# The end of the down projection: how the last output tile is summed and added to h, and how the final norm's row is spread over the partitions

A Trainium2 kernel in raw Bass, reviewed for correctness before it was run.

## The reference

~~~python
import math
import jax, jax.numpy as jnp
from jax import lax
import numpy as np
D_MODEL = 2048
BATCH = 1
SEQ = 256
DEPTH = 1
D_INNER_A = 3 * D_MODEL // 2
HEAD_DIM_A = 64
N_HEADS_A = D_INNER_A // HEAD_DIM_A
N_GROUPS_A = 8
HEADS_PER_GROUP = N_HEADS_A // N_GROUPS_A
D_STATE_A = 128
CONV_A = 4
CHUNK = 256
CONV_DIM_A = D_INNER_A + 2 * N_GROUPS_A * D_STATE_A
D_S5 = D_MODEL // 2
S5_GROUP = 16
N_GROUPS_S5 = D_S5 // S5_GROUP
S5_STATE = 64
D_FF = 256 * ((8 * D_MODEL // 3 + 255) // 256)
CONV_FFN = 3
EPS = 1e-6
DT_MIN = 1e-3
DT_MAX = 1e-1
EIG_MAX = -1e-4
IN_COLS = D_INNER_A + CONV_DIM_A + N_HEADS_A + D_S5 + 2 * D_MODEL
kernel_name = "hybrid_ssd_s5_gated_convffn"
def rmsnorm(x, w):
    xf = x.astype(jnp.float32)
    xf = xf * lax.rsqrt(jnp.mean(xf * xf, axis=-1, keepdims=True) + EPS)
    return xf.astype(x.dtype) * w
def causal_dwconv(x, w, b):
    k = w.shape[0]
    y = lax.conv_general_dilated(
        x, w[:, None, :].astype(x.dtype), window_strides=(1,), padding=[(k - 1, 0)],
        dimension_numbers=("NWC", "WIO", "NWC"), feature_group_count=x.shape[-1])
    return y + b
def segsum(a):
    t = a.shape[-1]
    ar = jnp.broadcast_to(a[..., :, None], a.shape + (t,))
    strict = jnp.tril(jnp.ones((t, t), dtype=bool), k=-1)
    cs = jnp.cumsum(jnp.where(strict, ar, 0.0), axis=-2)
    incl = jnp.tril(jnp.ones((t, t), dtype=bool), k=0)
    return jnp.where(incl, cs, -jnp.inf)
def ssd_chunked(xh, da, bm, cm):
    b, seqlen = xh.shape[:2]
    nc = -(-seqlen // CHUNK)
    pad = nc * CHUNK - seqlen
    if pad:
        xh = jnp.pad(xh, ((0, 0), (0, pad), (0, 0), (0, 0), (0, 0)))
        da = jnp.pad(da, ((0, 0), (0, pad), (0, 0), (0, 0)))
        bm = jnp.pad(bm, ((0, 0), (0, pad), (0, 0), (0, 0)))
        cm = jnp.pad(cm, ((0, 0), (0, pad), (0, 0), (0, 0)))
    X = xh.reshape(b, nc, CHUNK, N_GROUPS_A, HEADS_PER_GROUP, HEAD_DIM_A)
    A = da.reshape(b, nc, CHUNK, N_GROUPS_A, HEADS_PER_GROUP).transpose(0, 3, 4, 1, 2)
    Bc = bm.reshape(b, nc, CHUNK, N_GROUPS_A, D_STATE_A)
    Cc = cm.reshape(b, nc, CHUNK, N_GROUPS_A, D_STATE_A)
    a_cs = jnp.cumsum(A, axis=-1)
    decay_in = jnp.exp(segsum(A))
    cb = jnp.einsum("bclgn,bcsgn->bgcls", Cc, Bc)
    y_diag = jnp.einsum("bgcls,bgrcls,bcsgrp->bclgrp", cb, decay_in, X)
    decay_states = jnp.exp(a_cs[..., -1:] - a_cs)
    states = jnp.einsum("bclgn,bgrcl,bclgrp->bcgrpn", Bc, decay_states, X)
    states = jnp.concatenate([jnp.zeros_like(states[:, :1]), states], axis=1)
    chunk_decay = jnp.exp(segsum(jnp.pad(a_cs[..., -1], ((0, 0), (0, 0), (0, 0), (1, 0)))))
    new_states = jnp.einsum("bgrzc,bcgrpn->bzgrpn", chunk_decay, states)
    states = new_states[:, :-1]
    y_off = jnp.einsum("bclgn,bcgrpn,bgrcl->bclgrp", Cc, states, jnp.exp(a_cs))
    y = (y_diag + y_off).reshape(b, nc * CHUNK, N_GROUPS_A, HEADS_PER_GROUP, HEAD_DIM_A)
    return y[:, :seqlen]
def mamba2_mixer(z, xbc, dt_raw, conv_w, conv_b, dt_bias, a_log, d_skip, norm_w, w_proj):
    b, seqlen, _ = z.shape
    f32 = jnp.float32
    xbc = jax.nn.silu(causal_dwconv(xbc, conv_w, conv_b))
    gn = N_GROUPS_A * D_STATE_A
    xs, bm, cm = jnp.split(xbc, [D_INNER_A, D_INNER_A + gn], axis=-1)
    dt = jax.nn.softplus(dt_raw.astype(f32) + dt_bias.astype(f32))
    a = -jnp.exp(a_log.astype(f32))
    dt_g = dt.reshape(b, seqlen, N_GROUPS_A, HEADS_PER_GROUP)
    xh = xs.astype(f32).reshape(b, seqlen, N_GROUPS_A, HEADS_PER_GROUP, HEAD_DIM_A)
    y = ssd_chunked(xh * dt_g[..., None],
                    dt_g * a.reshape(N_GROUPS_A, HEADS_PER_GROUP),
                    bm.astype(f32).reshape(b, seqlen, N_GROUPS_A, D_STATE_A),
                    cm.astype(f32).reshape(b, seqlen, N_GROUPS_A, D_STATE_A))
    y = y + d_skip.astype(f32).reshape(N_GROUPS_A, HEADS_PER_GROUP)[:, :, None] * xh
    y = y.reshape(b, seqlen, D_INNER_A) * jax.nn.silu(z.astype(f32))
    yg = y.reshape(b, seqlen, N_GROUPS_A, D_INNER_A // N_GROUPS_A)
    yg = yg * lax.rsqrt(jnp.mean(yg * yg, axis=-1, keepdims=True) + EPS)
    y = yg.reshape(b, seqlen, D_INNER_A).astype(z.dtype) * norm_w
    return y @ w_proj
def _lin_rec(e1, e2):
    a1, b1 = e1
    a2, b2 = e2
    return a1 * a2, a2 * b1 + b2
def s5_mixer(u, lam_re, lam_im, log_dt, b_re, b_im, c_re, c_im, d_skip, w_glu):
    b, seqlen, _ = u.shape
    f32 = jnp.float32
    ug = u.astype(f32).reshape(b, seqlen, N_GROUPS_S5, S5_GROUP)
    lam = lax.complex(jnp.minimum(lam_re.astype(f32), EIG_MAX), lam_im.astype(f32))
    dt = jnp.exp(log_dt.astype(f32))[:, None]
    lam_bar = jnp.exp(lam * dt)
    bmat = lax.complex(b_re.astype(f32), b_im.astype(f32))
    cmat = lax.complex(c_re.astype(f32), c_im.astype(f32))
    b_bar = ((lam_bar - 1.0) / lam)[..., None] * bmat
    bu = jnp.einsum("gpc,blgc->blgp", b_bar, ug.astype(jnp.complex64))
    a_el = jnp.broadcast_to(lam_bar, bu.shape)
    _, states = lax.associative_scan(_lin_rec, (a_el, bu), axis=1)
    y = jnp.einsum("gcp,blgp->blgc", cmat, states).real + d_skip.astype(f32).reshape(N_GROUPS_S5, S5_GROUP) * ug
    y = jax.nn.gelu(y.reshape(b, seqlen, D_S5)).astype(u.dtype)
    val, gate = jnp.split(y @ w_glu, 2, axis=-1)
    return val * jax.nn.sigmoid(gate)
def conv_glu_ffn(hn, w_up, conv_w, conv_b, w_down):
    up = causal_dwconv(hn @ w_up, conv_w, conv_b)
    gate, val = jnp.split(up, 2, axis=-1)
    return (jax.nn.silu(gate) * val) @ w_down
def setup_inputs(seed: int = 0) -> dict:
    key = jax.random.key(seed)
    ks = jax.random.split(key, 28)
    f32 = jnp.float32
    L = DEPTH
    def nrm(k, shape, scale):
        return jax.random.normal(k, shape, f32) * scale
    log_lo, log_hi = math.log(DT_MIN), math.log(DT_MAX)
    dt0 = jnp.exp(jax.random.uniform(ks[6], (L, N_HEADS_A), f32, log_lo, log_hi))
    dt_bias = dt0 + jnp.log(-jnp.expm1(-dt0))
    lam_im0 = math.pi * jnp.arange(S5_STATE, dtype=f32)
    return {
        "x": nrm(ks[0], (BATCH, SEQ, D_MODEL), 1.0),
        "norm_mix_w": 1.0 + nrm(ks[1], (L, D_MODEL), 0.02),
        "w_in": nrm(ks[2], (L, D_MODEL, IN_COLS), D_MODEL ** -0.5),
        "conv_a_w": nrm(ks[3], (L, CONV_A, CONV_DIM_A), CONV_A ** -0.5),
        "conv_a_b": nrm(ks[4], (L, CONV_DIM_A), 0.01),
        "dt_bias": dt_bias,
        "a_log": jnp.log(jax.random.uniform(ks[7], (L, N_HEADS_A), f32, 1.0, 16.0)),
        "d_a": 1.0 + nrm(ks[8], (L, N_HEADS_A), 0.02),
        "norm_a_w": 1.0 + nrm(ks[9], (L, D_INNER_A), 0.02),
        "w_proj_a": nrm(ks[10], (L, D_INNER_A, D_MODEL), D_INNER_A ** -0.5),
        "s5_lam_re": -0.5 + nrm(ks[11], (L, N_GROUPS_S5, S5_STATE), 0.01),
        "s5_lam_im": lam_im0 + nrm(ks[12], (L, N_GROUPS_S5, S5_STATE), 0.01),
        "s5_log_dt": jax.random.uniform(ks[13], (L, N_GROUPS_S5), f32, log_lo, log_hi),
        "s5_b_re": nrm(ks[14], (L, N_GROUPS_S5, S5_STATE, S5_GROUP), (2 * S5_GROUP) ** -0.5),
        "s5_b_im": nrm(ks[15], (L, N_GROUPS_S5, S5_STATE, S5_GROUP), (2 * S5_GROUP) ** -0.5),
        "s5_c_re": nrm(ks[16], (L, N_GROUPS_S5, S5_GROUP, S5_STATE), S5_STATE ** -0.5),
        "s5_c_im": nrm(ks[17], (L, N_GROUPS_S5, S5_GROUP, S5_STATE), S5_STATE ** -0.5),
        "s5_d": nrm(ks[18], (L, D_S5), 1.0),
        "w_s5_glu": nrm(ks[19], (L, D_S5, 2 * D_MODEL), D_S5 ** -0.5),
        "w_out": nrm(ks[20], (L, D_MODEL, D_MODEL), D_MODEL ** -0.5),
        "norm_ffn_w": 1.0 + nrm(ks[21], (L, D_MODEL), 0.02),
        "w_up": nrm(ks[22], (L, D_MODEL, 2 * D_FF), D_MODEL ** -0.5),
        "conv_ffn_w": nrm(ks[23], (L, CONV_FFN, 2 * D_FF), CONV_FFN ** -0.5),
        "conv_ffn_b": nrm(ks[24], (L, 2 * D_FF), 0.01),
        "w_down": nrm(ks[25], (L, D_FF, D_MODEL), D_FF ** -0.5),
        "norm_final_w": 1.0 + nrm(ks[26], (D_MODEL,), 0.02),
    }
def reference(x, norm_mix_w, w_in, conv_a_w, conv_a_b, dt_bias, a_log, d_a, norm_a_w, w_proj_a,
              s5_lam_re, s5_lam_im, s5_log_dt, s5_b_re, s5_b_im, s5_c_re, s5_c_im, s5_d, w_s5_glu,
              w_out, norm_ffn_w, w_up, conv_ffn_w, conv_ffn_b, w_down, norm_final_w):
    sizes = [D_INNER_A, CONV_DIM_A, N_HEADS_A, D_S5, D_MODEL, D_MODEL]
    splits = [int(s) for s in np.cumsum(sizes)[:-1]]
    h = x
    for i in range(DEPTH):
        hn = rmsnorm(h, norm_mix_w[i])
        z, xbc, dt_raw, u, g_a, g_b = jnp.split(hn @ w_in[i], splits, axis=-1)
        y_a = mamba2_mixer(z, xbc, dt_raw, conv_a_w[i], conv_a_b[i], dt_bias[i], a_log[i], d_a[i],
                           norm_a_w[i], w_proj_a[i])
        y_b = s5_mixer(u, s5_lam_re[i], s5_lam_im[i], s5_log_dt[i], s5_b_re[i], s5_b_im[i],
                       s5_c_re[i], s5_c_im[i], s5_d[i], w_s5_glu[i])
        merged = jax.nn.sigmoid(g_a) * y_a + jax.nn.sigmoid(g_b) * y_b
        h = h + merged @ w_out[i]
        hn = rmsnorm(h, norm_ffn_w[i])
        h = h + conv_glu_ffn(hn, w_up[i], conv_ffn_w[i], conv_ffn_b[i], w_down[i])
    return rmsnorm(h, norm_final_w)
_drawn_inputs = setup_inputs
def setup_inputs(seed=0):
    import zlib
    import numpy as np
    out = dict(_drawn_inputs(seed))
    spreads = {}
    factors = {'norm_mix_w': 3.215,
     'conv_a_b': 7.714,
     'd_a': 64.0,
     'norm_a_w': 5.297,
     's5_lam_re': 64.0,
     's5_lam_im': 28.192,
     's5_log_dt': 29.088,
     's5_b_re': 39.352,
     's5_b_im': 39.904,
     's5_c_re': 40.024,
     's5_c_im': 39.776,
     'norm_ffn_w': 4.092,
     'conv_ffn_b': 8.0,
     'norm_final_w': 8.395}
    for name, (base, spread) in spreads.items():
        noise = np.random.default_rng([zlib.crc32(name.encode()), seed]).standard_normal(out[name].shape)
        drawn = base * np.exp(spread * noise) if base else spread * noise
        out[name] = __import__('jax').numpy.asarray(drawn.astype(out[name].dtype))
    for name, factor in factors.items():
        out[name] = (out[name] * factor).astype(out[name].dtype)
    return out
~~~

## The kernel before

This version passed the check below.

Parts that the change does not touch are left out, as marked.

~~~python
import math
from contextlib import ExitStack
import numpy as np
import concourse.bass as bass
from concourse import mybir
F32, F32R, I32 = mybir.dt.float32, mybir.dt.float32r, mybir.dt.int32
ALU, ACTF = mybir.AluOpType, mybir.ActivationFunctionType
ds = bass.ds
P = 128
L = 256
D_MODEL, D_INNER, D_S5, D_FF = 2048, 3072, 1024, 5632
HEADS, GROUPS = 48, 8
HPG = HEADS // GROUPS
HALF = HPG // 2
TPG = D_INNER // GROUPS // P
DT = 64 + HEADS
EPS, EIG_MAX = 1e-6, -1e-4
KT = D_MODEL // P
S5T = 32
RING = 4
UNIT = 4 * 256
ML = L + P
PHASES = {"u0": (1, 4, 1), "u": (3, 4, 3), "zx": (24, 4, 4), "bc": (8, 4, 4), "gate": (16, 4, 2),
          "proj": (8, 6, 2), "glu": (16, 2, 2), "out": (8, 4, 2), "up": (44, 4, 2), "down": (8, 11, 4)}
UNIT0, GROUP0, N_UNITS, N_ALL = {}, {}, 0, 0
for _n, (_g, _q, _b) in PHASES.items():
    UNIT0[_n], GROUP0[_n] = N_UNITS, N_ALL
    N_UNITS, N_ALL = N_UNITS + _g * _q, N_ALL + _g
PARM = {}
# ... lines 30 to 34 left out
N_PARM = _at
PIECES = [(0, 1), (1, 2)] + [(k, k + 2) for k in range(2, KT, 2)]
LOG2E, LN2_HI, LN2_LO = 1.4426950408889634, 0.693359375, -2.12194440054690583e-4
MAGIC = 12582912.0
TWO_PI = 6.2831850
# ... lines 40 to 56 left out
def build_program(nc, a, out):
    ctx = ExitStack()
    with ctx:
        base = nc.sbuf_base + -nc.sbuf_base % 64
        room = nc.sbuf_usable_end - base
        K = 1024
# ... lines 63 to 102 left out
        W = 176 * K
# ... lines 104 to 116 left out
        C = W + 21 * K
# ... lines 118 to 131 left out
        scr = nc.dram_tensor("decay_rows", (HEADS, ML), F32).ap()
        psum = ctx.enter_context(nc.psum_tensor("psum", [P, 8, 512], F32))
        BU = [psum[:, 6:8, 0:L], psum[:, 4:6, L:2 * L]]
        YS5 = psum[:, 5, 0:L]
        CB, XP = psum[:, 4, 0:ML], [psum[:, 5, 0:ML], psum[:, 6, 0:ML]]
        YY = [psum[:, 7, 0:L], psum[:, 7, L:2 * L], psum[:, 4, 0:L]]
        NS, WARM = psum[:, 7, 0:L], psum[:, 6, 0:P]
        DTS = psum[:, 4, 0:L]
        SUM_T, ROOT_T = psum[:, 4:6, 0:1], psum[:, 6, 0:L]
        DTT = psum[:, 5:7, ML:ML + HEADS]
        def sem(name):
            return ctx.enter_context(nc.semaphore(name))
# ... lines 144 to 179 left out
        def col(name, n):
            return parm[:, ds(n + PARM[name], 1)]
        def sums(g, half):
            b = 2 * (g % 2)
            return psum[:, b:b + 2, half * L:half * L + L]
        @block.sync
        def _(sp):
# ... lines 187 to 197 left out
            for name in list(PHASES)[1:]:
                groups, quads, per = PHASES[name]
                if name == "zx":
                    sp.dma_start(parm[:, KT:], a["parm"][:, KT:]).then_inc(parm_rest, 16)
                    sp.dma_start(craw[:, :, :, :], a["s5_c"]).then_inc(c_in, 16)
                    sp.wait_ge(u_ready, 1)
# ... lines 204 to 206 left out
                with sp.Fori(0, groups // per) as i:
                    for j in range(per * quads):
                        n = UNIT0[name] + j
                        sp.wait_ge(lo_ready, i * (per * quads) + (n - RING + 1))
                        first = 4 if name == "u" else 0
                        sp.dma_start(raw[:, n % RING, :],
                                     a["w_" + name][ds(i * (per * quads) + (first + j), 1), :, :]
                                     .rearrange("o p n -> (o p) n")).then_inc(w_in[n % RING], 16)
                        if name == "u" and 2 <= j < 10:
                            if j == 2:
# ... lines 217 to 227 left out
        def _(pool):
            step = Tally(pool, pool_step)
            G = nc.gpsimd
# ... lines 231 to 387 left out
            with pool.Fori(0, GROUPS - 1) as i:
                for half in range(2):
                    pool.wait_ge(y_ready, i * 2 + (half + 1))
                    load_decay(i + 1, half)
            pool.wait_ge(unit_used, UNIT0["out"])
            pool.dma_start(h[:, :, :], a["x"]).then_inc(h_in, 16)
            pool.wait_ge(unit_used, UNIT0["out"] + 4)
            step.done(nc.gpsimd.memset(ident_end[:, :], 0.0))
            nc.gpsimd.affine_select(out=ident_end[:, :], in_=ident_end[:, :], compare_op=ALU.not_equal, fill=1.0,
                                    base=0, pattern=[[-1, P]], channel_multiplier=1).then_inc(ident_ready, 1)
            for n in range(2):
                pool.wait_ge(ns_ready, n + 1)
                pool.wait_ge(sum_ready, GROUP0["out" if n == 0 else "down"])
                nc.gpsimd.memset(sqacc[:, :, :], 0.0).then_inc(sqacc_ready, 1)
                with pool.Fori(0, 8 - n) as i:
# ... lines 403 to 407 left out
        def _(act):
            step = Tally(act, act_step)
            fn = nc.scalar.activation
            def split_hi(n, ahead=0):
                s = n % RING
                act.wait_ge(w_in[s], ahead * (16 // RING) + 16 * (n // RING + 1))
                if n >= RING:
                    act.wait_ge(unit_used, ahead + (n - RING + 1))
                fn(whi[:, s, :], raw[:, s, :], ACTF.Copy).then_inc(hi_ready, 1)
            def take_hsum(g, end, gi=0, ui=0):
                act.wait_ge(unit_used, ui + end)
                if g:
                    act.wait_ge(sum_ready, gi + g)
                fn(hsum[:, :, :], sums(g, 1), ACTF.Copy).then_inc(hsum_ready, 1)
            def root(count, to, nth):
                fn(rs[:, :], NS, ACTF.Ln, bias=EPS, scale=1.0 / count).then_inc(ns_free, 1)
# ... lines 424 to 431 left out
            def weighed_hi(k):
                fn(nw[:, k, 0:L], xin[:, k, :], ACTF.Identity, scale=col("norm_mix", k)).then_inc(xwhi_ready, 1)
            act.dma_start(parm[:, 0:KT], a["parm"][:, 0:KT]).then_inc(parm_in, 16)
            act.wait_ge(const_ready, 1)
            fn(rs[:, 0:1], ones[:, 0:1], ACTF.Copy)
            act.wait_ge(parm_in, 16)
            for c in range(4):
                act.wait_ge(x_in[c], 16)
                for half, done in ((0, half_hi), (1, hi_ready)):
# ... lines 441 to 443 left out
                    w = slice(half * 2 * L, half * 2 * L + 2 * L)
                    fn(whi[:, c, w], raw[:, c, w], ACTF.Copy).then_inc(done, 1)
            for c in range(4):
                squares(c)
# ... lines 448 to 567 left out
            def group_hi(g):
                act.wait_ge(yv_ready, g + 1)
                fn(y_hl[:, ds(g * TPG, TPG), 0:L], zx[:, ds(g * TPG, TPG), 1, :], ACTF.Copy).then_inc(yhi_ready, 1)
            def gate_turn(i, prev, last=False):
                _, per, quads, u0, g0 = phase("gate")
                def hi(j):
# ... lines 574 to 671 left out
            def weighed_h_hi(g):
                act.wait_ge(hw_ready, g + 1)
                act.nop(nofuse=True)
                fn(nw[:, ds(g * 2, 2), 0:L], hw[:, :, :], ACTF.Copy).then_inc(hwhi_ready, 1)
            def residual_phase(name, n, i, r, prev=None, last=False):
                groups, quads, per = PHASES[name]
                u0, g0 = UNIT0[name], GROUP0[name]
# ... lines 679 to 683 left out
                if last and r == per - 1:
                    act.wait_ge(sqacc_ready, 17)
                    for t in range(2):
                        act.wait_ge(late_h, t + 1)
                        fn(sq[:, t, :], h[:, KT - 2 + t, :], ACTF.Square).then_inc(sq_ready, 1)
                        if t == 0:
                            fn(tsum[:, 0, 0:1], ones[:, 0:1], ACTF.Sqrt)
# ... lines 691 to 704 left out
            def ff_hi(g, skip=0):
                act.wait_ge(f_sum, g + 1)
                fn(ff[:, ds(g + skip, 1), 0:L], tsum[:, 0:1, :], ACTF.Copy).then_inc(f_hi, 1)
            def up_turn(i, r, prev, skip=0):
                _, per, quads, u0, g0 = phase("up")
# ... lines 710 to 734 left out
            act.wait_ge(sum_t_ready, 1)
            fn(rcol[:, :, :], SUM_T, ACTF.Sqrt, bias=EPS, scale=1.0 / D_MODEL).then_inc(root_ready, 1)
            for c, (k0, k1) in list(enumerate(PIECES))[1::2]:
                act.wait_ge(v_ready, 4 + c + 1)
# ... lines 739 to 741 left out
        def _(dve):
            step = Tally(dve, dve_step)
            V = nc.vector
            def split_lo(n, ahead=0):
                s = n % RING
                dve.wait_ge(hi_ready, ahead + (n + 1))
                V.tensor_tensor(wlo[:, s, :], raw[:, s, :], whi[:, s, :], ALU.subtract).then_inc(lo_ready, 1)
            def add_halves(to, g, gi=0):
                dve.wait_ge(hsum_ready, gi + (g + 1))
                V.tensor_tensor(to, sums(g, 0), hsum[:, :, :], ALU.add).then_inc(sum_ready, 1)
            def wide_rs(n):
                return rs[:, :].rearrange("p (o n) -> p o n", o=1).to_broadcast([P, n, L])
            def horner(to, x, coefs):
                step.done(V.tensor_scalar(to, x, coefs[0], None, ALU.mult))
# ... lines 756 to 764 left out
            for c in range(4):
                for half, ready, done in ((0, half_hi, half_lo), (1, hi_ready, lo_ready)):
                    for k in range(4 * c + 2 * half, 4 * c + 2 * half + 2):
                        weighed_lo(k)
                    dve.wait_ge(ready, c + 1)
                    w = slice(half * 2 * L, half * 2 * L + 2 * L)
                    V.tensor_tensor(wlo[:, c, w], raw[:, c, w], whi[:, c, w], ALU.subtract).then_inc(done, 1)
            dve.wait_ge(wdt_in, 64)
            V.tensor_tensor(wdt[:, :, :], wdt[:, :, :], parm[:, 0:KT].rearrange("p (k o) -> p k o", o=1)
                            .to_broadcast([P, KT, 64]), ALU.mult).then_inc(wdt_ready, 1)
            dve.wait_ge(xsq_ready, 2)
            mul(xsq[:, 0], xsq[:, 0], xsq[:, 1], ALU.add)
# ... lines 777 to 786 left out
            def dt_inputs():
                dve.wait_ge(rs_ready, 1)
                for k in range(2):
                    rows = slice(64 * k, 64 * k + 64)
                    V.tensor_tensor(tsum[rows, 0, 0:P], tsum[rows, 0, 0:P], rs[rows, k * P:k * P + P], ALU.mult
                                    ).then_inc(dt_scaled, 1)
# ... lines 793 to 806 left out
            def normed_lo(c):
                dve.wait_ge(vhi_ready, c + 1)
                k = slice(4 * c, 4 * c + 4)
                V.tensor_tensor(act16[:, k, L:2 * L], xin[:, k, :], act16[:, k, 0:L], ALU.subtract).then_inc(vlo_ready, 1)
            def u_group(r):
# ... lines 812 to 818 left out
            def lo(j):
                split_lo(UNIT0["u"] + j)
            u_sums(0)
            dve.wait_ge(dt_half, 2)
            for k in range(2):
                rows = slice(64 * k, 64 * k + 64)
                V.tensor_tensor(tsum[rows, 0, 0:P], DTS[rows, k * P:k * P + P], tsum[rows, 1, 0:P], ALU.add
                                ).then_inc(dt_sum, 1)
# ... lines 827 to 856 left out
            def phase(name):
                groups, quads, per = PHASES[name]
                return groups // per, per, quads, UNIT0[name], GROUP0[name]
            sin2, cos2 = [[tab[b][:, k:k + 1, :].to_broadcast([P, 2, L]) for b in range(2)] for k in range(2)]
            def s5_fractions(count):
                dve.wait_ge(angm_ready, count)
# ... lines 863 to 875 left out
            def s5_scan(tile):
                step.hold()
                m = s5k[:, 1, ds(tile, 1)].to_broadcast([P, L])
                for k in range(2):
                    step.begun(V.tensor_tensor_scan(sx[:, k, :], m, sx[:, k, :], 0.0, ALU.mult, ALU.add))
            def s5_turn_on(r):
                step.hold()
                V.tensor_tensor(st[r][0][:, :, :], sx[:, :, :], cos2[r % 2], ALU.mult)
                V.tensor_tensor(st[r][1][:, :, :], sx[:, :, :], sin2[r % 2], ALU.mult).then_inc(x5_ready, 1)
            def conv_pair(to, tile, taps, w, b, ready, tap_done=False):
                for k in range(taps - (2 if tap_done else 1), -1, -1):
                    off = 3 - (taps - 1) + k
# ... lines 888 to 910 left out
            def group_conv(name, i, r):
# ... lines 912 to 920 left out
                if name == "zx":
                    to = [zx[:, ds(i * 4 + (r - 1 + t), 1), 1, :].rearrange("p o n -> p (o n)") for t in range(2)]
                    conv_pair(to, i * 4 + (r - 1), 4, "conv_a_w", "conv_a_b", conv_done, True)
                else:
                    to = [bc[:, ds(i * 4 + r, 1), t, :].rearrange("p o n -> p (o n)") for t in range(2)]
                    conv_pair(to, i * 8 + (24 + 2 * r), 4, "conv_a_w", "conv_a_b", conv_done, True)
            def cpad_free(name, i, r):
                if name == "bc":
# ... lines 929 to 931 left out
            def mixer_turn(name, i, blk, prev):
                _, per, quads, u0, g0 = phase(name)
                start = prev[0] == "u"
                for r in range(per):
                    def lo(j):
                        split_lo(u0 + r * quads + j + RING, i * (per * quads))
                    before = (name, i, r - 1) if r else prev
                    last = name == "bc" and i == 1 and r == per - 1
# ... lines 940 to 974 left out
            def group_lo(g):
                q = ds(g * TPG, TPG)
                dve.wait_ge(yhi_ready, g + 1)
                V.tensor_tensor(y_hl[:, q, L:2 * L], zx[:, q, 1, :], y_hl[:, q, 0:L],
                                ALU.subtract).then_inc(ylo_ready, 1)
            def gate_turn(i, prev, first_scan=False, next_scan=True):
                _, per, quads, u0, g0 = phase("gate")
                def lo(j):
                    split_lo(u0 + j + RING, i * 8)
                def scan(half, ahead=0):
                    dve.wait_ge(dec_in[half], i * 16 + (16 + 16 * ahead))
# ... lines 986 to 989 left out
                def blocks(half):
                    dve.wait_ge(exp_ready, i * 2 + (half + 1))
                    V.tensor_tensor(dec[half][:, :, :], dec[half][:, :, :],
                                    cbm[:, :].rearrange("p (o n) -> p o n", o=1).to_broadcast([P, HALF, ML]),
                                    ALU.mult).then_inc(m_ready, 1)
                def tokens():
# ... lines 996 to 1000 left out
                    for k in range(2):
                        ins = V.tensor_tensor(
                            xtok[:, k, :].rearrange("p (h n) -> p h n", h=HPG),
                            XP[k].rearrange("p (h n) -> p h n", h=HPG),
                            dtt[:, k, ds(i * HPG, HPG)].rearrange("p (h o) -> p h o", o=1).to_broadcast([P, HPG, 64]),
                            ALU.mult)
                    step.done(ins)
# ... lines 1008 to 1055 left out
                add_halves(gates[:, ds(i * 4 + 2, 2), :], g0 + 1, i * 2)
            gate_turn(0, None, next_scan=False)
            gate_turn(1, 0, first_scan=True)
            with dve.Fori(2, GROUPS - 1) as i:
                step.enter(i, 3, 2)
                gate_turn(i, i - 1)
                step.leave(GROUPS - 1)
            gate_turn(GROUPS - 1, GROUPS - 2, next_scan=False)
            def proj_turn(i):
                _, per, quads, u0, g0 = phase("proj")
                start = isinstance(i, int)
                for r in range(per):
                    for j in range(quads):
                        split_lo(u0 + r * quads + j + RING, i * (per * quads))
                        if start and r == 0 and j == 0:
                            group_norm(GROUPS - 1)
# ... lines 1072 to 1087 left out
                dve.wait_ge(glu_sig, g + 1)
                mul(tsum[:, 0, :], tsum[:, 0, :], tsum[:, 1, :])
                mul(tsum[:, 0:1, :], tsum[:, 0:1, :], gb)
                V.tensor_tensor(ga, ga, tsum[:, 0:1, :], ALU.add).then_inc(m_sum, 1)
            def merged_lo(g):
                dve.wait_ge(m_hi, g + 1)
                to = act16[:, ds(g, 1), :]
                V.tensor_tensor(to[:, :, L:2 * L], gates[:, ds(g, 1), :], to[:, :, 0:L], ALU.subtract).then_inc(m_lo, 1)
            def glu_turn(i, r, prev):
                _, per, quads, u0, g0 = phase("glu")
                split_lo(u0 + r * 2 + RING, i * 4)
                if prev is not None:
                    merge(prev)
                split_lo(u0 + r * 2 + 1 + RING, i * 4)
                if prev is not None:
                    merged_lo(prev)
                add_halves(tsum[:, :, :], g0 + r, i * 2)
            glu_turn(0, 0, None)
            glu_turn(0, 1, 0)
            with dve.Fori(1, 8) as i:
                step.enter(i, 4, 1)
                glu_turn(i, 0, i * 2 - 1)
                glu_turn(i, 1, i * 2)
                step.leave(8)
            merge(15)
            merged_lo(15)
            def weigh_h(g):
                if not (isinstance(g, int) and g == 0):
                    dve.wait_ge(hwlo_ready, g)
                dve.wait_ge(sum_ready, g + (GROUP0["out"] + 1))
                for t in range(2):
                    ins = V.tensor_scalar(hw[:, t, :], h[:, ds(g * 2 + t, 1), :].rearrange("p o n -> p (o n)"),
                                          col("norm_ffn", g * 2 + t), None, ALU.mult)
                ins.then_inc(hw_ready, 1)
            def weigh_out(g):
                dve.wait_ge(sum_ready, g + (GROUP0["down"] + 1))
                for k in (2 * g, 2 * g + 1):
                    step.begun(V.tensor_scalar(vn[:, k, :], h[:, k, :], col("norm_final", k), None, ALU.mult))
            def weighed_h_lo(g):
                dve.wait_ge(hwhi_ready, g + 1)
                to = nw[:, ds(g * 2, 2), :]
                V.tensor_tensor(to[:, :, L:2 * L], hw[:, :, :], to[:, :, 0:L], ALU.subtract).then_inc(hwlo_ready, 1)
            def late_adds(t):
                g, k = GROUP0["down"] + 7, KT - 2 + t
                dve.wait_ge(late_sum, t + 1)
                mul(h[:, k, :], sums(g, 0)[:, t, :], h[:, k, :], ALU.add)
                V.tensor_tensor(h[:, k, :], sums(g, 1)[:, t, :], h[:, k, :], ALU.add).then_inc(late_h, 1)
                dve.wait_ge(late_h, t + 1)
                step.begun(V.tensor_scalar(vn[:, k, :], h[:, k, :], col("norm_final", k), None, ALU.mult))
            def residual_phase(name, i, r, prev=None, last=False):
                groups, quads, per = PHASES[name]
                u0, g0 = UNIT0[name], GROUP0[name]
                for j in range(quads):
                    if not (last and r == per - 1 and j >= quads - RING):
                        split_lo(u0 + r * quads + j + RING, i * (per * quads))
                    if prev is not None and j == 0:
                        if name == "out":
                            weigh_h(prev)
                        else:
                            weigh_out(prev)
                    if prev is not None and j == 2 and name == "out":
                        weighed_h_lo(prev)
                if last and r == per - 1:
                    for t in range(2):
                        late_adds(t)
                    return
                hg = h[:, ds(i * (2 * per) + 2 * r, 2), :]
                dve.wait_ge(h_in, 16)
                dve.wait_ge(hsum_ready, i * per + (g0 + r + 1))
                mul(hg, hg, hsum[:, :, :], ALU.add)
                V.tensor_tensor(hg, sums(g0 + r, 0), hg, ALU.add).then_inc(sum_ready, 1)
            residual_phase("out", 0, 0)
            residual_phase("out", 0, 1, 0)
            with dve.Fori(1, 4) as i:
                step.enter(i, 2, 1)
                residual_phase("out", i, 0, i * 2 - 1)
                residual_phase("out", i, 1, i * 2)
                step.leave(4)
            weigh_h(7)
            weighed_h_lo(7)
            def ff_product(g):
                dve.wait_ge(silu2_done, g + 1)
                V.tensor_tensor(tsum[:, 0, :], tsum[:, 0, :], tsum[:, 1, :], ALU.mult).then_inc(f_sum, 1)
            def ff_lo(g, skip=0):
                dve.wait_ge(f_hi, g + 1)
                to = ff[:, ds(g + skip, 1), :]
                V.tensor_tensor(to[:, :, L:2 * L], tsum[:, 0:1, :], to[:, :, 0:L], ALU.subtract).then_inc(f_lo, 1)
                dve.wait_ge(f_lo, g + 1)
            def up_turn(i, r, prev, skip=0):
                _, per, quads, u0, g0 = phase("up")
                for j in range(4):
                    split_lo(u0 + r * 4 + j + RING, i * 8)
                    if prev is not None and j == 1:
                        ff_product(prev)
# ... lines 1182 to 1195 left out
            up_turn(8, 0, 15)
            up_turn(8, 1, 16, KT)
            with dve.Fori(9, 22) as i:
                step.enter(i, 12, 9)
                up_turn(i, 0, i * 2 - 1, KT)
                up_turn(i, 1, i * 2, KT)
                step.leave(22)
            ff_product(43)
            ff_lo(43, KT)
            for i in range(2):
                for r in range(4):
                    residual_phase("down", i, r, prev=i * 4 + r - 1 if i or r else None, last=i == 1)
            dve.wait_ge(root_ready, 1)
            V.reciprocal(rcol[:, :, :], rcol[:, :, :]).then_inc(inv_ready, 1)
            step.hold()
            dve.wait_ge(row_ready, 1)
            for k0, k1 in PIECES:
                row = ROOT_T.rearrange("p (o n) -> p o n", o=1).to_broadcast([P, k1 - k0, L])
                V.tensor_tensor(vn[:, k0:k1, :], vn[:, k0:k1, :], row, ALU.mult).then_inc(v_ready, 1)
        @block.tensor
        def _(pe):
            mm = nc.tensor.matmul
            def unit(name, r, q, act, i=0):
                groups, quads, per = PHASES[name]
                n, g = UNIT0[name] + r * quads + q, GROUP0[name] + r
                if name != "u0":
                    pe.wait_ge(lo_ready, i * (per * quads) + (n + 1))
                if q == 0 and g + (i * per if isinstance(i, int) else 0) >= 2:
                    pe.wait_ge(sum_ready, i * per + (g - 1))
                s, b = n % RING, 2 * (g % 2)
                for k in range(4):
                    row = 4 * q + k
                    if name == "u0":
                        pe.wait_ge(xwlo_ready, row + 1)
                        pe.wait_ge(half_lo if k < 2 else lo_ready, n + 1)
                    x = act[:, row + (KT if name == "down" and row >= KT else 0), :]
                    first, last = q == 0 and k == 0, q == quads - 1 and k == 3
                    tiles = range(2)
                    def cols(t):
                        return slice(k * L + t * P, k * L + t * P + P)
                    for t in tiles:
                        mm(psum[:, b + t, :], whi[:, s, cols(t)], x, start=first, stop=False)
                    for t in tiles:
                        ins = mm(psum[:, b + t, L:2 * L], wlo[:, s, cols(t)], x[:, 0:L], start=False, stop=last)
                ins.then_inc(unit_used, 1)
            def ones_sum(parts):
                for k, x in enumerate(parts):
                    ins = mm(NS, ones[:, :], x, start=k == 0, stop=k == len(parts) - 1)
                return ins
            pe.wait_ge(const_ready, 1)
            for k in range(17):
                mm(WARM, ones[:, :], ones[:, :], start=True, stop=True)
            for q in range(4):
                unit("u0", 0, q, nw)
            pe.wait_ge(wdt_ready, 1)
            for k in range(KT):
                ins = mm(DTS[64 * (k % 2):64 * (k % 2) + 64], wdt[:, k, :], xin[:, k, :], start=k < 2, stop=k >= KT - 2)
            ins.then_inc(dts_ready, 1)
            unit("u", 0, 0, nw)
# ... lines 1255 to 1260 left out
            pe.wait_ge(u_ready, 1)
            def s5_drive(blk, r, first=False):
                pe.wait_ge(ubs_ready, blk + 1)
                if not (first and r == 0):
# ... lines 1265 to 1273 left out
                for k, u in enumerate((ubs, ubx0 if first else ubx)):
                    for j in (r, r + 1):
                        rows = slice(32 * (j ^ 2 * k), 32 * (j ^ 2 * k) + 32)
                        ins = mm(BU[j % 2][:, k, :], bz[rows, k, :], u[rows, :], start=True, stop=True)
                ins.then_inc(bu_ready, 1)
            def s5_products(blk):
# ... lines 1280 to 1282 left out
                for k in range(4):
                    for r in range(4):
                        c = ncz[:, r, :] if k == 3 else cz[:, r, (0, 1, 1)[k], :]
                        ins = mm(YS5[32 * r:32 * r + 32], c, st[r][k // 2][:, (0, 1, 0, 1)[k], :], start=k == 0, stop=k == 3)
                ins.then_inc(y5_ready, 1)
            def mixer_turn(name, i, blk, prev):
# ... lines 1289 to 1305 left out
            def gate_turn(i, prev):
                def heads(half):
                    pe.wait_ge(m_ready, i * 2 + (half + 1))
                    for k in range(HALF):
                        hd = half * HALF + k
                        y = YY[hd // 2][64 * (hd % 2):64 * (hd % 2) + 64]
                        x = slice(64 * hd, 64 * hd + 64)
                        mm(y, xtok[:, 0, x], dec[half][:, k, 0:L], start=True, stop=False)
                        ins = mm(y[:, P:L], xtok[:, 1, x], dec[half][:, k, L:ML], start=False, stop=True)
                    ins.then_inc(y_ready, 1)
                unit("gate", 0, 0, act16, i)
# ... lines 1317 to 1320 left out
                    unit("gate", 0, 1, act16, i)
                    unit("gate", 0, 2, act16, i)
                    s5_products(7)
                    unit("gate", 0, 3, act16, i)
                    pe.wait_ge(y5_out, 8)
                pe.wait_ge(staged, i * 2 + 2)
                c = bc[:, ds(i, 1), 1, :].rearrange("p o n -> p (o n)")
                mm(CB[:, 0:L], bst[:, 0:P], c, start=True, stop=True)
                mm(CB[:, L:ML], bst[:, P:L], c[:, P:L], start=True, stop=True).then_inc(cb_ready, 1)
                if prev is None:
                    pe.wait_ge(dt_row, 1)
                    for k in range(2):
                        rows = slice(64 * k, 64 * k + HEADS)
                        nc.tensor.transpose(DTT[:, k, :], rs[rows, 0:P], ident[rows, rows])
                for k in range(2):
                    for t in range(TPG):
                        ins = nc.tensor.transpose(XP[k][:, t * P:t * P + P], xst[:, t, k * P:k * P + P], ident[:, :])
                ins.then_inc(xp_ready, 1)
                if prev is not None:
                    unit("gate", 0, 2, act16, i)
                    unit("gate", 0, 3, act16, i)
                unit("gate", 1, 0, act16, i)
                if prev is None:
                    for q in range(1, 4):
                        unit("gate", 1, q, act16, i)
                else:
                    pe.wait_ge(ns_free, i + 1)
                heads(0)
                heads(1)
                if prev is not None:
                    for q in range(1, 4):
                        unit("gate", 1, q, act16, i)
            gate_turn(0, None)
            with pe.Fori(1, GROUPS) as i:
                gate_turn(i, i - 1)
            def late_tile(t):
                _, quads, per = PHASES["down"]
                b = 2 * ((GROUP0["down"] + 2 * per - 1) % 2) + t
                for q in (quads - 2, quads - 1):
                    n = UNIT0["down"] + (2 * per - 1) * quads + q
                    s = n % RING
                    if t == 0:
                        pe.wait_ge(lo_ready, n + 1)
                    for k in range(4):
                        x, w = ff[:, 4 * q + k + KT, :], slice(k * L + t * P, k * L + t * P + P)
                        mm(psum[:, b, :], whi[:, s, w], x, start=False, stop=False)
                        ins = mm(psum[:, b, L:2 * L], wlo[:, s, w], x[:, 0:L], start=False,
                                 stop=q == quads - 1 and k == 3)
                ins.then_inc(late_sum, 1)
            def plain_turn(name, i, src, ready=None, need=None):
                groups, quads, per = PHASES[name]
                for r in range(per):
                    late = name == "down" and isinstance(i, int) and i == 1 and r == per - 1
                    for q in range(quads - 2 if late else quads):
                        if ready is not None and r == 0:
                            pe.wait_ge(ready, need(q))
                        unit(name, r, q, src, i)
                        if name == "proj" and ready is not None and r == 0 and q == 0:
                            group_squares(GROUPS - 1)
                        if name == "up" and ready is not None and r == 0 and q == 2:
                            pe.wait_ge(sqacc_ready, 9)
                            ones_sum([sqacc[:, k, :] for k in range(2)]).then_inc(ns_ready, 1)
            for name, src, ready, need in (("proj", y_hl, ylo_ready, lambda q: (4 * q + 3) // TPG + 1),
                                           ("glu", yb_hl, y5_lo, lambda q: 1),
                                           ("out", act16, m_lo, lambda q: 4 * q + 4),
                                           ("up", nw, hwlo_ready, lambda q: 2 * q + 2),
                                           ("down", ff, f_lo, lambda q: 4 * q + 4)):
                groups, quads, per = PHASES[name]
                plain_turn(name, 0, src, ready, need)
                if name == "down":
                    plain_turn(name, 1, src)
                else:
                    with pe.Fori(1, groups // per) as i:
                        plain_turn(name, i, src)
            late_tile(0)
            late_tile(1)
            pe.wait_ge(sqacc_ready, 17)
            for k in range(4):
                if k >= 2:
                    pe.wait_ge(sq_ready, 14 + k)
                for t in range(2):
                    ins = mm(SUM_T[:, t, :], (sqacc if k < 2 else sq)[:, k % 2, t * P:t * P + P], ones[:, 0:1],
                             start=k == 0, stop=k == 3)
            ins.then_inc(sum_t_ready, 1)
            pe.wait_ge(ident_ready, 1)
            pe.wait_ge(inv_ready, 1)
            for t in range(2):
                ins = mm(ROOT_T[:, t * P:t * P + P], rcol[:, t, :].to_broadcast([P, P]), ident_end[:, :],
                         start=True, stop=True)
            ins.then_inc(row_ready, 1)
    return nc
def _units(w):
    rows, cols = w.shape
    w = w.reshape(rows // 512, 4, P, cols // 256, 256).transpose(3, 0, 2, 1, 4)
    return np.ascontiguousarray(w).reshape(-1, P, UNIT)
def _pairs(x, y, width=P):
    lead = x.shape[:-1]
    x, y = x.reshape(*lead, -1, 1, width), y.reshape(*lead, -1, 1, width)
    return np.concatenate([x, y], axis=-2).reshape(*lead, -1)
def _tiles(v):
    return v.reshape(-1, P).T
def _conv(w):
    return w.reshape(w.shape[0], -1, P).transpose(2, 1, 0).reshape(P, -1)
def kernel(**inputs):
    import concourse.bacc as bacc
    from concourse.bass_utils import run_bass_kernel_spmd
    v = {k: np.asarray(x) for k, x in inputs.items()}
    w_in = v["w_in"][0]
    cut = np.cumsum([0, D_INNER, D_INNER, 1024, 1024, HEADS, D_S5, 2 * D_MODEL])
    z, x, b, c, dt, u, gate = (w_in[:, cut[k]:cut[k + 1]] for k in range(7))
    glu, up = v["w_s5_glu"][0], v["w_up"][0]
    cw, cb, fw, fb = v["conv_a_w"][0], v["conv_a_b"][0], v["conv_ffn_w"][0], v["conv_ffn_b"][0]
    def xbc_order(m):
        return np.concatenate([m[..., :D_INNER], _pairs(m[..., D_INNER:D_INNER + 1024], m[..., D_INNER + 1024:])], axis=-1)
    def halves(m):
        n = m.shape[-1] // 2
        return _pairs(m[..., :n], m[..., n:])
    a = {
        "x": np.ascontiguousarray(v["x"][0].reshape(L, KT, P).transpose(2, 1, 0)),
        "w_dt": _units(w_in[:, cut[4]:cut[4] + 256]), "w_u": _units(u), "w_zx": _units(_pairs(z, x, 256)),
        "w_bc": _units(_pairs(b, c)), "w_gate": _units(gate), "w_proj": _units(v["w_proj_a"][0]),
        "w_glu": _units(halves(glu)), "w_out": _units(v["w_out"][0]), "w_up": _units(halves(up)),
        "w_down": _units(v["w_down"][0]),
        "dtp": np.ascontiguousarray(np.stack([v["dt_bias"][0], v["a_log"][0]], axis=1)),
        "s5_lam": np.ascontiguousarray(np.stack(
            [v["s5_lam_re"][0], v["s5_lam_im"][0],
             np.broadcast_to(v["s5_log_dt"][0][:, None], (64, 64))]).reshape(3, S5T, P).transpose(2, 0, 1)),
        "s5_c": np.ascontiguousarray(np.stack([v["s5_c_re"][0], v["s5_c_im"][0]])
                                     .transpose(0, 1, 3, 2).reshape(2, S5T, P, 16).transpose(2, 0, 1, 3)),
        "s5_b": np.ascontiguousarray(np.stack([v["s5_b_re"][0], v["s5_b_im"][0]]).transpose(1, 3, 0, 2)),
    }
    a["parm"] = np.ascontiguousarray(np.concatenate([
        _tiles(v["norm_mix_w"][0]), _tiles(v["norm_ffn_w"][0]), _tiles(v["norm_final_w"]), _tiles(v["norm_a_w"][0]),
        _tiles(np.repeat(v["d_a"][0], 64)), _conv(xbc_order(cw)), _tiles(xbc_order(cb)), _conv(halves(fw)),
        _tiles(halves(fb)), _tiles(v["s5_d"][0])], axis=1))
    nc = bacc.Bacc("TRN2", target_bir_lowering=False, num_devices=1)
    aps = {k: nc.dram_tensor(f"in_{k}", m.shape, mybir.dt.from_np(m.dtype), kind="ExternalInput").ap()
           for k, m in a.items()}
    out = nc.dram_tensor("out", (P, KT, L), F32, kind="ExternalOutput").ap()
# ... lines 1460 to 1464 left out
~~~

## The change

The change shortens the kernel's tail. For the last output tile of the down projection, the tensor engine finishes the correction half (`whi` times the low part of x, plus `wlo` times the high part) first and signals it. It then runs the remaining main products while the vector engine already adds the correction half to `h`; a third count of `late_sum` releases the main half. The row of inverse roots is now made by PE transposes of the broadcast column instead of full fp32 matmuls against the identity.

~~~diff
--- before.py
+++ after.py
@@ -1129,10 +1129,12 @@
                 V.tensor_tensor(to[:, :, L:2 * L], hw[:, :, :], to[:, :, 0:L], ALU.subtract).then_inc(hwlo_ready, 1)
             def late_adds(t):
                 g, k = GROUP0["down"] + 7, KT - 2 + t
                 dve.wait_ge(late_sum, t + 1)
-                mul(h[:, k, :], sums(g, 0)[:, t, :], h[:, k, :], ALU.add)
-                V.tensor_tensor(h[:, k, :], sums(g, 1)[:, t, :], h[:, k, :], ALU.add).then_inc(late_h, 1)
+                mul(h[:, k, :], sums(g, 1)[:, t, :], h[:, k, :], ALU.add)
+                if t == 1:
+                    dve.wait_ge(late_sum, 3)
+                V.tensor_tensor(h[:, k, :], sums(g, 0)[:, t, :], h[:, k, :], ALU.add).then_inc(late_h, 1)
                 dve.wait_ge(late_h, t + 1)
                 step.begun(V.tensor_scalar(vn[:, k, :], h[:, k, :], col("norm_final", k), None, ALU.mult))
             def residual_phase(name, i, r, prev=None, last=False):
                 groups, quads, per = PHASES[name]
@@ -1362,12 +1364,22 @@
                     if t == 0:
                         pe.wait_ge(lo_ready, n + 1)
                     for k in range(4):
                         x, w = ff[:, 4 * q + k + KT, :], slice(k * L + t * P, k * L + t * P + P)
-                        mm(psum[:, b, :], whi[:, s, w], x, start=False, stop=False)
-                        ins = mm(psum[:, b, L:2 * L], wlo[:, s, w], x[:, 0:L], start=False,
-                                 stop=q == quads - 1 and k == 3)
+                        end = t == 0 and q == quads - 1 and k == 3
+                        if t == 0:
+                            mm(psum[:, b, :], whi[:, s, w], x, start=False, stop=False)
+                        else:
+                            mm(psum[:, b, L:2 * L], whi[:, s, w], x[:, L:2 * L], start=False, stop=False)
+                        ins = mm(psum[:, b, L:2 * L], wlo[:, s, w], x[:, 0:L], start=False, stop=end)
                 ins.then_inc(late_sum, 1)
+                if t == 1:
+                    for q in (quads - 2, quads - 1):
+                        s = (UNIT0["down"] + (2 * per - 1) * quads + q) % RING
+                        for k in range(4):
+                            x, w = ff[:, 4 * q + k + KT, 0:L], slice(k * L + P, k * L + 2 * P)
+                            ins = mm(psum[:, b, 0:L], whi[:, s, w], x, start=False, stop=q == quads - 1 and k == 3)
+                    ins.then_inc(late_sum, 1)
             def plain_turn(name, i, src, ready=None, need=None):
                 groups, quads, per = PHASES[name]
                 for r in range(per):
                     late = name == "down" and isinstance(i, int) and i == 1 and r == per - 1
@@ -1404,10 +1416,10 @@
             ins.then_inc(sum_t_ready, 1)
             pe.wait_ge(ident_ready, 1)
             pe.wait_ge(inv_ready, 1)
             for t in range(2):
-                ins = mm(ROOT_T[:, t * P:t * P + P], rcol[:, t, :].to_broadcast([P, P]), ident_end[:, :],
-                         start=True, stop=True)
+                ins = nc.tensor.transpose(ROOT_T[:, t * P:t * P + P], rcol[:, t, :].to_broadcast([P, P]),
+                                          ident_end[:, :])
             ins.then_inc(row_ready, 1)
     return nc
 def _units(w):
     rows, cols = w.shape
~~~

## The check

The check is the build for the chip, then a run in the instruction-level simulator with its race detector on. The run must end, and the outputs must be finite and agree with the reference within bounds. The ways it can end:

A. it passes
B. a data race: two accesses to the same memory (SBUF, PSUM or DRAM) that nothing orders, a PSUM bank conflict among them
C. a semaphore race: a wait that different increments can meet, or an increment or clear that is not ordered with a wait and can change what the wait sees
D. deadlock or hang: instructions wait on each other for ever, whether the build finds the cycle, the simulator stops, or the run times out
E. NaN or inf turns up in an output or on the way
F. wrong values: finite, but they differ from the reference by more than the check allows
G. a read of memory that was never written or still holds another tile's data, or an access out of bounds
H. the build refuses the kernel: no space, an operand or instruction that the hardware rules do not allow, or a check of the builder such as low-precision accumulation
I. the chip stops the program with an error

## The review, before the run

**PSUM placement of the last group.** `GROUP0["down"]` is 1+3+24+8+16+8+16+8+44 = 128, so the late group is g = 135 and its pair starts at bank 2. Tile t=0 lies in bank 2 and t=1 in bank 3. Both halves of a tile share one bank: `sums(g, 0)` takes columns 0:256 and `sums(g, 1)` takes columns 256:512.

**Old order.** `late_tile(0)` finished bank 2 and signalled. The vector engine then read bank 2 while PE wrote bank 3. The signal for t=1 came after every write to bank 3, so reader and writer never shared a bank.

**New order for t=1.** PE issues 16 matmuls into `psum[:, b, L:2 * L]` of bank 3, and the first `ins.then_inc(late_sum, 1)` brings the count to 2. It then issues eight more into `psum[:, b, 0:L]`, still bank 3, on all 128 partitions.

The vector engine passes `dve.wait_ge(late_sum, t + 1)` at 2. It at once runs `mul(h[:, k, :], sums(g, 1)[:, t, :], h[:, k, :], ALU.add)`, which reads bank 3, columns 256:512, on all partitions.

Nothing holds those eight matmuls behind that read. `dve.wait_ge(late_sum, 3)` guards only the second add, and PE waits on nothing between the two increments. The byte ranges are disjoint, but bank and quadrants are the same.

The Trainium skill's PSUM page says that a TensorE write and a VectorE read of one bank and quadrant at once collide, disjoint columns included, and that the guard must be by bank. The overlap is no rare accident: PE goes straight on, and the read starts as soon as the count reaches 2. This place deserves the least trust.

**Accumulation state.** The bank 3 group is still open when its upper half is read, since `end` is false for t=1 and the stop comes with the last main product. The skill's PSUM page says that the hardware allows a synchronised mid-group read. The bits are already set from q = 0..8, and no new `start=True` touches the bank, so the sums accumulate properly.

**Counts.** `late_sum` rises to 1, 2, 3 on PE in order, and DVE waits for 1, 2, 3. `late_h` still rises once per tile.

**Ring slots.** The late units are 496+77+9 = 582 and 583, in slots 2 and 3. The second loop computes the same slots. These are the last of 584 units, and `split_hi` is skipped for `j >= quads - RING` in that turn, so `whi` is not overwritten before the second pass.

**Values.** For t=1 the slice `k * L + P : k * L + 2 * P` equals the old `w`, and the row index `4 * q + k + KT` is unchanged. The upper half still gets whi·x_lo + wlo·x_hi and the lower half whi·x_hi. Only the order of the two fp32 adds into `h` changes.

**Same-engine order on DVE.** `mul` followed by a reader of `h` is the pattern of the old code; the added wait does not weaken it.

**Transposes.** `ROOT_T` is bank 6, 256 columns. The input is [128, 128] by broadcast, the identity is [128, 128], and the output is [128, 128]. The result `in.T @ identity` puts rcol[n] in column n of each row, as before. A zero-step stationary operand was already used by the old matmul, and nothing accumulates there. `ident_ready` and `inv_ready` still come before, and `row_ready` is on the last transpose. The dtypes of `rcol` and `ident_end` are not in the shown lines, so a small risk of a builder refusal remains.

**Uninitialised reads.** None are added: both halves of bank 3 were written by the earlier units of the group.

Chances: A 0.14, B 0.77, C 0.01, D 0.01, E 0.01, F 0.02, G 0.01, H 0.02, I 0.01

Forecast: B

## The result

The version failed with a data race.

~~~text
PsumBankConflict: PSUM bank conflict (core 0): DVE READ(psum) and the earlier PE WRITE(psum) both use PSUM bank 3, partitions 0-31, and nothing orders them: the earlier instruction is PE instruction #9746 and engine DVE is only synchronized with PE instructions through #9742. Two engines may not access one 2048-byte PSUM bank within the same 32-partition quadrant at the same time, reads included and whether or not their bytes overlap (here partitions 0-127 on PE and 0-127 on DVE): the bank is one single-ported RAM per partition and the hardware does not arbitrate. On trn2 the NEFF runs to completion and NRT reports TRAINIUM_NC_ERROR_TYPE_PSUM_COLLISION (NRT_EXEC_COMPLETED_WITH_ERR, code 1004), a colliding read can return corrupted data and a colliding Activation or DVE write is mostly dropped; measured for every pairing of a PE write, an Activation read or write and a DVE read or write in one block, clean across quadrants and across banks. Order the two with a semaphore wait, or put them on different banks. (neuron-cc's scheduler fences such pairs, in a pass concourse does not run; Tile serializes the accesses to each PSUM bank.)
Prior Instruction I-11437 :  PE Matmult out=[dt.float32@psum_set+1536:[[4096, 128], [1, 256]]] in=[dt.float32r@ff_57_set+28160:[[30720, 128], [1, 256]], dt.float32r@whi_50_set+2944:[[4096, 128], [1, 128]]] start_tensor_calc=False stop_tensor_calc=False tile_size=(128, 128) tile_position=(0, 0) 
Current Instruction I-6836 : DVE TensorTensor wait:S[late_sum]>=2 out=[dt.float32@h_62_set+3840:[[4096, 128], [1, 256]]] in=[dt.float32@psum_set+1792:[[4096, 128], [1, 256]], dt.float32@h_62_set+3840:[[4096, 128], [1, 256]]] op=AluOpType.add  update:S[dve_step]++1
~~~

## The repair

A later version passed the same check. Against the failing version:

~~~diff
--- before.py
+++ after.py
@@ -132,18 +132,19 @@
         scr = nc.dram_tensor("decay_rows", (HEADS, ML), F32).ap()
         psum = ctx.enter_context(nc.psum_tensor("psum", [P, 8, 512], F32))
         BU = [psum[:, 6:8, 0:L], psum[:, 4:6, L:2 * L]]
         YS5 = psum[:, 5, 0:L]
         CB, XP = psum[:, 4, 0:ML], [psum[:, 5, 0:ML], psum[:, 6, 0:ML]]
         YY = [psum[:, 7, 0:L], psum[:, 7, L:2 * L], psum[:, 4, 0:L]]
         NS, WARM = psum[:, 7, 0:L], psum[:, 6, 0:P]
         DTS = psum[:, 4, 0:L]
         SUM_T, ROOT_T = psum[:, 4:6, 0:1], psum[:, 6, 0:L]
+        LAST = psum[:, 7, 0:L]
         DTT = psum[:, 5:7, ML:ML + HEADS]
         def sem(name):
             return ctx.enter_context(nc.semaphore(name))
         x_in, w_in, b_in = [[sem(f"{n}{k}") for k in range(4)] for n in ("x_in", "w_in", "b_in")]
         parm_in, s5_in, h_in, out_done, scr_w = map(sem, ("parm_in", "s5_in", "h_in", "out_done", "scr_w"))
         dec_in = [sem("dec_in0"), sem("dec_in1")]
         hi_ready, lo_ready, unit_used, hsum_ready, sum_ready = map(
             sem, ("hi_ready", "lo_ready", "unit_used", "hsum_ready", "sum_ready"))
         dve_step, act_step, pool_step, const_ready = map(sem, ("dve_step", "act_step", "pool_step", "const_ready"))
@@ -1124,22 +1125,24 @@
                 for k in (2 * g, 2 * g + 1):
                     step.begun(V.tensor_scalar(vn[:, k, :], h[:, k, :], col("norm_final", k), None, ALU.mult))
             def weighed_h_lo(g):
                 dve.wait_ge(hwhi_ready, g + 1)
                 to = nw[:, ds(g * 2, 2), :]
                 V.tensor_tensor(to[:, :, L:2 * L], hw[:, :, :], to[:, :, 0:L], ALU.subtract).then_inc(hwlo_ready, 1)
             def late_adds(t):
                 g, k = GROUP0["down"] + 7, KT - 2 + t
                 dve.wait_ge(late_sum, t + 1)
-                mul(h[:, k, :], sums(g, 1)[:, t, :], h[:, k, :], ALU.add)
+                mul(h[:, k, :], sums(g, 0)[:, t, :], h[:, k, :], ALU.add)
                 if t == 1:
+                    mul(h[:, k, :], sums(g, 1)[:, t, :], h[:, k, :], ALU.add)
                     dve.wait_ge(late_sum, 3)
-                V.tensor_tensor(h[:, k, :], sums(g, 0)[:, t, :], h[:, k, :], ALU.add).then_inc(late_h, 1)
+                V.tensor_tensor(h[:, k, :], LAST if t == 1 else sums(g, 1)[:, t, :], h[:, k, :], ALU.add
+                                ).then_inc(late_h, 1)
                 dve.wait_ge(late_h, t + 1)
                 step.begun(V.tensor_scalar(vn[:, k, :], h[:, k, :], col("norm_final", k), None, ALU.mult))
             def residual_phase(name, i, r, prev=None, last=False):
                 groups, quads, per = PHASES[name]
                 u0, g0 = UNIT0[name], GROUP0[name]
                 for j in range(quads):
                     if not (last and r == per - 1 and j >= quads - RING):
                         split_lo(u0 + r * quads + j + RING, i * (per * quads))
                     if prev is not None and j == 0:
@@ -1359,31 +1362,32 @@
                 _, quads, per = PHASES["down"]
                 b = 2 * ((GROUP0["down"] + 2 * per - 1) % 2) + t
                 for q in (quads - 2, quads - 1):
                     n = UNIT0["down"] + (2 * per - 1) * quads + q
                     s = n % RING
                     if t == 0:
                         pe.wait_ge(lo_ready, n + 1)
                     for k in range(4):
                         x, w = ff[:, 4 * q + k + KT, :], slice(k * L + t * P, k * L + t * P + P)
-                        end = t == 0 and q == quads - 1 and k == 3
+                        end = q == quads - 1 and k == 3
                         if t == 0:
                             mm(psum[:, b, :], whi[:, s, w], x, start=False, stop=False)
                         else:
                             mm(psum[:, b, L:2 * L], whi[:, s, w], x[:, L:2 * L], start=False, stop=False)
                         ins = mm(psum[:, b, L:2 * L], wlo[:, s, w], x[:, 0:L], start=False, stop=end)
                 ins.then_inc(late_sum, 1)
                 if t == 1:
                     for q in (quads - 2, quads - 1):
                         s = (UNIT0["down"] + (2 * per - 1) * quads + q) % RING
                         for k in range(4):
                             x, w = ff[:, 4 * q + k + KT, 0:L], slice(k * L + P, k * L + 2 * P)
-                            ins = mm(psum[:, b, 0:L], whi[:, s, w], x, start=False, stop=q == quads - 1 and k == 3)
+                            ins = mm(LAST, whi[:, s, w], x, start=q == quads - 2 and k == 0,
+                                     stop=q == quads - 1 and k == 3)
                     ins.then_inc(late_sum, 1)
             def plain_turn(name, i, src, ready=None, need=None):
                 groups, quads, per = PHASES[name]
                 for r in range(per):
                     late = name == "down" and isinstance(i, int) and i == 1 and r == per - 1
                     for q in range(quads - 2 if late else quads):
                         if ready is not None and r == 0:
                             pe.wait_ge(ready, need(q))
                         unit(name, r, q, src, i)
~~~

## Which parts matter

Each of these was run through the same check:

- only the part of the repair at lines 141 to 141 (from `DTT = psum[:, 5:7, ML:ML + HEADS]`) of the failing version: failed with a data race, as before
- the repair without its part at lines 1133 to 1136 (from `mul(h[:, k, :], sums(g, 1)[:, t, :], h[:, k, :], ALU.add)`) of the failing version: gave wrong values ("output 0 (1, 256, 2048): relative error 1.043e-01 (under 2e-2 is asked for); farthest at (0, 168, 1978): 2.4419350624084473 for 19.25647735595703")

## Why

**The fault.** For tile t=1, the new `late_tile` raises `late_sum` to 2 and then goes on writing the bank that this count lets the vector engine read.

The count comes from the first `ins.then_inc(late_sum, 1)`, after 16 matmuls into `psum[:, b, L:2 * L]`. The second loop follows at once with eight matmuls into `psum[:, b, 0:L]`. With g = 135 the pair starts at bank 2, so for t=1 b is 3, and both halves lie in bank 3.

On the vector engine, `dve.wait_ge(late_sum, t + 1)` passes at 2, and `mul(h[:, k, :], sums(g, 1)[:, t, :], h[:, k, :], ALU.add)` reads columns 256:512 of bank 3. The added `dve.wait_ge(late_sum, 3)` comes after that read, so it guards only the second add. No wait on PE separates the two increments.

**The message, decoded.** The DVE input `psum_set+1792` is 3·512 + 256, the upper half of bank 3. Its output `h_62_set+3840` is 15·256, so k = 15 and t = 1.

The PE output `psum_set+1536` is 3·512, the lower half of bank 3. Its moving operand `ff_57_set+28160` is 55·512, so 4q + k + KT = 55, which gives q = 9 and k = 3. The weights at 2944 are 2·1024 + 3·256 + 128, which is slot 2, k = 3, tile 1.

That is the fourth matmul of the second loop. DVE is synchronised through #9742 and the conflicting matmul is #9746. This fits #9742 being the last correction matmul, which carries the second count, with four main products after it. The bytes are disjoint, but the rule works by bank and 32-partition quadrant.

**What removes it.** The repair sends the eight late products to `LAST`, which is `psum[:, 7, 0:L]`. At count 2 PE has then made its last write to bank 3, so DVE may read both halves of it. Count 3 releases bank 7. This is a cure: the same semaphore that DVE already waits on now orders the late tile's accesses to bank 3.

**What the partial runs decide.**
- The `LAST` line alone only names a slice that nothing uses, and the race stayed as before.
- With the PE part but without the DVE part, the check reported wrong values instead of a race. The redirect on PE therefore removes the conflict.
- The DVE part is needed for the values. Without it `h` never receives the late products of tile 15. The farthest element, column 1978, lies in tile 15 (1920 to 2047). The missing share is 8 of 44 row blocks in one of 16 tiles. If the down product dominated `h` and its terms were alike, that would give sqrt(8/44/16) ≈ 0.107, near the reported 1.043e-01.

In the new bank `start=q == quads - 2 and k == 0` opens a fresh sum. Earlier users of bank 7 include `BU`, `YY` and `NS`, so the flag is needed by reasoning; leaving it out was not run. The change of `end` closes the bank 3 group at count 2; its separate effect was not run. For t=0 the order of the two adds goes back to the old one. That has no part in the fault, because count 1 follows every write to bank 2.

The PE transposes for `ROOT_T` are untouched by the repair and stayed in the version that passed.

**Another cure, not run.** Moving `dve.wait_ge(late_sum, 3)` above the first add for t=1 would also order the bank, at the price of the overlap the change was made for. The evidence does not show how much time either form saves or costs.

## On a chip

Yes, whenever the two overlap in time: the Trainium skill's PSUM page reports that a TensorE write and a VectorE read of one bank and quadrant, disjoint columns included, raise `PSUM_COLLISION` (status 1004) and mostly return wrong data to the reader. Here that would spoil tile 15 of `h`, and through its squares the final norm. That the overlap would occur in a given run on a chip is not shown, but the code puts nothing between the two accesses to prevent it.

## The review in hindsight

The review named the fault and its letter. The deciding step was to work out the bank with numbers (g = 135, bank 3 for t=1) and then to ask what PE still writes after the count that DVE waits on: "Nothing holds those eight matmuls behind that read." It did not let the added `dve.wait_ge(late_sum, 3)` settle the matter, and saw that this wait stands after the first read.

Its remarks on ring slots and the transposes agree with the later version, which kept both and passed. Its remark that the sums accumulate properly in bank 3 was not tested for the eight late main products, since the later version forms their sum in bank 7.

One sentence is looser than the code allows: "the read starts as soon as the count reaches 2". DVE must first finish `late_adds(0)`, including its wait on `late_h`, so the read may start later. The message has it conflicting with the fourth of the eight late products. The race does not depend on the exact moment.

## What to carry to other kernels

When a change signals part of a PSUM result early, list every write that the producer still makes after the signal, and compare banks and quadrants, not columns. A later wait does not protect a read that stands before it. One way to let an engine read while PE goes on is to put the remaining products in another bank, start a fresh sum there, and have the reader wait for that bank and add it. Check first that every earlier access to that bank is ordered before the new writes, and that no other sum is open there for the fresh start to clear. In the run without the reader's part the race was gone, but the values were wrong.
